# A change to a kernel

A Trainium2 kernel in raw Bass. Each change is traced through the code before it is run; then its result is given, and at the end why.

## The inputs

From the reference program:

~~~python
D_MODEL = 2048
BATCH = 1
SEQ = 256
DEPTH = 1
DEC_BATCH = 8
DEC_SEQ = 4
PAST_LEN = 256
PAGE_SIZE = 128
HEAD_DIM = 128
N_HEADS = D_MODEL // HEAD_DIM
H_A = N_HEADS // 2
H_M = N_HEADS - H_A
W_A = H_A * HEAD_DIM
W_M = H_M * HEAD_DIM
MIX_WIDTH = W_A + W_M
QK_M = 2 * W_M
N_IN = 3 * W_A + H_A + QK_M + 2 * W_M + 2 * H_M
D_FF = 128 * ((8 * D_MODEL // 3 + 127) // 128)
CONV_W = 4
MLSTM_CHUNK = 64
Q_BLOCK = 128
EPS = 1e-6
ATTN_SCALE = HEAD_DIM ** -0.5
kernel_name = 'fox_mlstm_parallel_heads_macaron_step'
~~~

The reference program's inputs, by name, type and shape:

~~~text
x_prompt: float32 [1, 256, 2048]
x_sample: float32 [8, 4, 2048]
cache_k: float32 [1, 20, 128, 8, 128]
cache_v: float32 [1, 20, 128, 8, 128]
cache_logf: float32 [1, 20, 128, 8]
state_conv: float32 [1, 8, 3, 2048]
state_C: float32 [1, 8, 8, 128, 128]
state_n: float32 [1, 8, 8, 128]
state_m: float32 [1, 8, 8]
page_table: int32 [8, 2]
g_ffn1: float32 [1, 2048]
w1_gate: float32 [1, 2048, 5504]
w1_up: float32 [1, 2048, 5504]
w1_down: float32 [1, 5504, 2048]
g_mix: float32 [1, 2048]
w_in: float32 [1, 2048, 7192]
b_fox_f: float32 [1, 8]
b_m_i: float32 [1, 8]
b_m_f: float32 [1, 8]
conv_w: float32 [1, 4, 2048]
conv_b: float32 [1, 2048]
g_q: float32 [1, 128]
g_k: float32 [1, 128]
g_out_a: float32 [1, 8, 128]
g_out_m: float32 [1, 8, 128]
w_out: float32 [1, 2048, 2048]
g_ffn2: float32 [1, 2048]
w2_gate: float32 [1, 2048, 5504]
w2_up: float32 [1, 2048, 5504]
w2_down: float32 [1, 5504, 2048]
~~~

## The kernel

This version passes the check below. Parts that the changes do not touch are left out, as marked.

~~~python
from contextlib import ExitStack
import concourse.bass as bass
from concourse import mybir
from concourse.alu_op_type import AluOpType as ALU
F32 = mybir.dt.float32
F32R = mybir.dt.float32r
I32 = mybir.dt.int32
ACT = mybir.ActivationFunctionType
AX = mybir.AxisListType
P = 128
D = 2048
KD = D // P
TP = 256
NB = 8
TS = 4
SM = NB * TS
T = TP + SM
H = 8
HD = 128
NPG = 2
CHUNK = 23
CW = 4
QK = 2 * H * HD
EPS = 1e-6
SCALE = float(HD) ** -0.5
BIG = 1.0e30
N_IN = 7192
COL_F_A = 3 * H * HD
COL_M = COL_F_A + H
COL_I_M = N_IN - 2 * H
UW = 1024
SLOTS = 4
NBANK = 8
EXT = CW - 1 + TP
EXTS = CW - 1 + TS
EXTW = EXT + NB * EXTS
TT = [(0, P), (1, P), (2, SM)]
class Group:
    def __init__(self, turn, index, nk, real, tiles):
        self.turn, self.index, self.real, self.tiles = turn, index, real, tiles
        self.turns = nk // SLOTS
        self.width = P * len(tiles)
# ... lines 43 to 56 left out
def build(nc, A, O):
# ... lines 58 to 60 left out
    def sem(name):
        if name not in sems:
            sems[name] = ctx.enter_context(nc.semaphore(name))
        return sems[name]
    def area(side):
        scope = ExitStack()
        return scope, lambda name, shape, dt=F32: scope.enter_context(nc.sbuf_tensor(name, shape, dt, side=side))
    def twin(side, alloc, name, shape):
        scope, s_ = area(side)
        with scope:
            rounded = s_(name + "_r", shape, F32R)
        return alloc(name, shape), rounded
    ctx.enter_context(nc.allow_non_contiguous_dma(reason="a few small transposed state vectors"))
    keep, t_ = area("left")
    ctx.enter_context(keep)
    ident, ones = t_("ident", [P, P]), t_("ones", [P, P])
    upper = t_("upper", [P, P])
    neg_upper, neg_ones = t_("neg_upper", [P, P]), t_("neg_ones", [P, P])
# ... lines 79 to 91 left out
    G = t_("G", [P, 3, 3 * H])
    LF = t_("LF", [P, 3, 2 * H])
    pages_sb = t_("pages_sb", [1, NB * NPG], I32)
    X = t_("X", [P, KD, T])
# ... lines 96 to 106 left out
    ps = ctx.enter_context(nc.psum_tensor("ps", [P, NBANK, 512], F32))
    V_FFN, V_MIX, V_CB, V_CW, V_GQ, V_GK, V_GA, V_GM = (0, 32), 16, 48, 64, 128, 129, 130, 138
# ... lines 109 to 112 left out
    def operand_memory(name):
        scope, r_ = area("right")
        with scope:
            return r_(name + "_hi", [P, KD, T], F32R), r_(name + "_lo", [P, KD, T], F32R)
# ... lines 117 to 121 left out
    C = r_("C", [P, 2, NB, HD])
# ... lines 123 to 128 left out
    def swiglu_memory(n):
        scope, l_ = area("left")
        with scope:
            x = x0 if n == 0 else (l_("x1_hi", [P, KD, T], F32R), l_("x1_lo", [P, KD, T], F32R))
            return dict(x=x, hid=(l_(f"hid_hi{n}", [P, CHUNK, T], F32R), l_(f"hid_lo{n}", [P, CHUNK, T], F32R)),
                        gate=l_(f"gate{n}", [P, 4, T]), up=l_(f"up{n}", [P, 4, T]))
    mem = [swiglu_memory(0)]
    scope_mixer, m_ = area("left")
    with scope_mixer:
        ya = m_("ya", [P, H, T])
        scope, l_ = area("left")
        with scope:
# ... lines 141 to 162 left out
            VRING = len(v_page)
# ... lines 164 to 193 left out
    bank_done, banks_free = sem("bank_done"), sem("banks_free")
    small_loaded, pool_const = sem("small_loaded"), sem("pool_const")
    out_stored = sem("out_stored")
    G_A, G_M, G_O = groups["in_a"].index, groups["in_m"].index, groups["out"].index
    def wait_bank(eng, g, turn, gi, b):
        n = len(g.tiles)
        if b < n - 1:
            eng.wait_ge(bank_done, gi * (NBANK - 1) + (b + 1 if b < n - 2 else NBANK - 1))
        else:
            eng.wait_ge(w_used, (turn + g.turns) * 2 + 2)
    X_OP = (mem[0]["x"], (xm_hi, xm_lo), mem[1]["x"])
# ... lines 205 to 212 left out
    def tiles_of(w):
        return w[0].rearrange("(k p) n -> k p n", p=P)
# ... lines 215 to 218 left out
        def load_turn(turn, slots, parts, fresh=False):
            for s in slots:
                if not fresh:
                    sp.wait_ge(w_hi_ready, turn * SLOTS + (s + 1 - SLOTS))
                    sp.wait_ge(w_lo_ready, turn * SLOTS + (s + 1 - SLOTS))
                for c, src in parts(s):
                    sp.dma_start(w_raw[:, s, c:c + src.shape[-1]], src).then_inc(w_loaded[s], 32 // len(parts(s)))
        def load_group(g, turn, unit_src, start=0):
            whole = g.real // SLOTS
            with sp.Fori(start, whole) as kt:
                load_turn(turn + kt, range(SLOTS), lambda s: unit_src(kt * SLOTS + s))
            if whole < g.turns:
                load_turn(turn + whole, range(SLOTS), lambda s: unit_src(min(whole * SLOTS + s, g.real - 1)))
        def load_swiglu(n):
            def gate_up(col, w):
                return lambda k: [(0, wg[n][k, :, bass.ds(col, w)]), (w, wu[n][k, :, bass.ds(col, w)])]
            def down(k0, col):
                return lambda k: [(0, wd[n][k + k0, :, bass.ds(col, UW)])]
# ... lines 237 to 256 left out
        def columns(w, col, n):
            return lambda k: [(0, w[k, :, bass.ds(col, n)])]
# ... lines 259 to 273 left out
        def load_page(cache, p, dst, loaded):
            pid = sp.value_load(pages_sb[0:1, p:p + 1], min_val=0, max_val=cache.shape[1] - 1)
            sp.dma_start(dst, cache[0][bass.ds(pid, 1), :, :, :].rearrange("a s h d -> (a s) (h d)")).then_inc(
                loaded, 16)
        def load_first_pages():
            sp.wait_ge(small_loaded, 16 * 16)
            sp.wait_ge(banks_free, NBANK + G_A * NBANK)
            for p in range(3):
                load_page(A["cache_k"], p, page[:, p, :], sem(f"page_loaded{p}"))
# ... lines 283 to 298 left out
            def load_state(h):
                sp.dma_start(C[:, h % 2, :, :], A["state_C"][0, :, h, :, :].rearrange("b d e -> d b e")).then_inc(
                    sem(f"C_loaded{h % 2}"), 16)
# ... lines 302 to 319 left out
    SUM_QK, SUM_Y = 0, 16
    @block.gpsimd
    def _(pool):
        nc.gpsimd.memset(ones[:, :], 1.0).then_inc(pool_const, 1)
        nc.gpsimd.memset(ident[:, :], 0.0).then_inc(pool_const, 1)
        pool.wait_ge(pool_const, 2)
        nc.gpsimd.affine_select(out=upper[:, :], in_=ones[:, :], compare_op=ALU.is_ge, fill=0.0, base=0,
                                pattern=[[1, P]], channel_multiplier=-1)
        nc.gpsimd.affine_select(out=lower[:, :], in_=ones[:, :], compare_op=ALU.is_ge, fill=0.0, base=0,
                                pattern=[[-1, P]], channel_multiplier=1)
        nc.gpsimd.affine_select(out=block4[:, :].rearrange("p (b t) -> p b t", t=TS),
                                in_=ones[0:SM, 0:SM].rearrange("p (b t) -> p b t", t=TS), compare_op=ALU.is_ge,
                                fill=0.0, base=0, pattern=[[-TS, NB], [0, TS]], channel_multiplier=1)
        nc.gpsimd.affine_select(out=ident[:, :], in_=ident[:, :], compare_op=ALU.not_equal, fill=1.0, base=0,
                                pattern=[[-1, P]], channel_multiplier=1).then_inc(pool_const, 1)
        pool.wait_ge(pool_const, 3)
        nc.gpsimd.affine_select(out=block4[:, :].rearrange("p (b t) -> p b t", t=TS),
                                in_=block4[:, :].rearrange("p (b t) -> p b t", t=TS), compare_op=ALU.is_ge,
                                fill=0.0, base=TS - 1, pattern=[[TS, NB], [0, TS]],
                                channel_multiplier=-1).then_inc(pool_const, 1)
        def small(dst, src):
            pool.dma_start(dst, src).then_inc(small_loaded, 16)
# ... lines 342 to 356 left out
        def store(dst, src):
            pool.dma_start(dst, src).then_inc(out_stored, 16)
# ... lines 359 to 426 left out
    NGRP = {"c": 1, "a": 5, "b": 5}
    EARLY = KD // 2
    @block.scalar
    def _(act):
        def split_hi(turn, slot, width):
            act.wait_ge(w_loaded[slot], turn * 32 + 32)
            if not (isinstance(turn, int) and turn == 0):
                act.wait_ge(w_used, turn * 2 + (slot // 2 + 1))
            nc.scalar.copy(w_hi[:, slot, 0:width], w_raw[:, slot, 0:width]).then_inc(w_hi_ready, 1)
        def split_turns(g, turn, n, after):
            with act.Fori(1, n) as kt:
                for s in range(SLOTS):
                    split_hi(turn + kt, s, g.width)
            split_pair(turn + n, 0, after)
        def split_pair(turn, s, width):
            split_hi(turn, s, width)
            split_hi(turn, s + 1, width)
        def split_groups(g, n, after, last=False):
            split_turns(g, g.turn, n * g.turns, after)
            if not last:
                split_pair(g.turn + n * g.turns, 2, after)
        def square(i, src):
            if i >= 4:
                act.wait_ge(sem("sum_done"), i - 3)
            nc.scalar.activation(sq_ring[i % 4], src, ACT.Square).then_inc(sem("sq_ready"), 1)
        def operand_hi(t, dst):
            act.wait_ge(sem("xn_tmp"), t + 1)
            nc.scalar.copy(dst[:, t, :], xt[:, t % 2, :]).then_inc(sem("xn_hi"), 1)
        def x_hi(i, t):
            x_final(act, i, t)
            gain = (V_FFN[0], V_MIX, V_FFN[1])[i] + t
            nc.scalar.activation(X_OP[i][0][:, t, :], X[:, t, :], ACT.Copy,
                                 scale=vecs[:, gain:gain + 1]).then_inc(sem("xn_hi"), 1)
        def x_square(i, t):
            x_final(act, i, t)
            if t >= 3:
                act.wait_ge(sem("x_added"), (KD - 1) * i + t - 2)
            elif i >= 1:
                act.wait_ge(sem("x_added"), (KD - 1) * i)
            nc.scalar.activation(x_acc if t == 0 else x_sq[t % 2], X[:, t, :], ACT.Square).then_inc(sem("x_squared"), 1)
        def sqrt(i, out, src):
            act.wait_ge(sem("mean_ready"), i + 1)
            nc.scalar.activation(out, src, ACT.Sqrt).then_inc(sem("sqrt_ready"), 1)
# ... lines 470 to 505 left out
                def silus(i):
                    for j in range(len(g.tiles) // 2):
                        act.wait_ge(sem("gate_scaled"), i * 4 + (t0 + j + 1))
                        nc.scalar.activation(gate[:, j, :], gate[:, j, :], ACT.Silu).then_inc(sem("silu_ready"), 1)
# ... lines 510 to 545 left out
        def head_square(j):
            square(SUM_QK + j, (qa if j < H else ka)[:, j % H, :])
        def natural_copy(dst, bank, i, made, name):
            t, half, n = i // 2, i % 2, TT[i // 2][1]
            act.wait_ge(sem(made), i + 1)
            nc.scalar.copy(dst[0:n, t, half * 512:half * 512 + 512], ps[0:n, bank, :]).then_inc(sem(name), 1)
        for i in range(1, 4):
            turn0 = g.turn + i * g.turns
# ... lines 554 to 588 left out
        def p_exp(h):
            act.wait_ge(sem("s_masked"), h + 1)
            b = h % 2
            for q, c0, c1 in ((0, 0, P), (1, P, 384)):
                nc.scalar.activation(Sm[:, b, c0:c1], Sm[:, b, c0:c1], ACT.Exp, bias=nmx[:, b, q:q + 1],
                                     accum_out=den[:, b, q:q + 1]).then_inc(sem("p_exp"), 1)
        def pt_copy(h):
            act.wait_ge(sem("pt_done"), h + 1)
            if h >= 2:
                act.wait_ge(sem("o_done"), h - 1)
            nc.scalar.copy(PT[:, h % 2, :], ps[:, 2 + h % 2, 0:384]).then_inc(sem("pt_ready"), 1)
        def keys_copy(p):
            act.wait_ge(sem("kpT_done"), 2 * p + 1)
            if p >= 2:
                act.wait_ge(sem("sT_done"), p - 1)
            nc.scalar.copy(kpT[:, p % 2, 0:512], ps[:, 5, :]).then_inc(sem("kpT_lo"), 1)
# ... lines 605 to 642 left out
        for b in range(2):
            act.wait_ge(sem("s_all_done"), b + 1)
            nc.scalar.copy(s_all[:, 4 * b:4 * b + 4, :, :], ps[:, 6 + b, 0:384].rearrange(
                "p (h r s) -> p h r s", h=4, r=3)).then_inc(sem("s_all_ready"), 1)
        act.wait_ge(sem("ws_logits"), 1)
        nc.scalar.activation(Ws[:, :, :], Ws[:, :, :], ACT.Exp).then_inc(sem("ws_exp"), 1)
# ... lines 649 to 684 left out
    def _(dve):
        chain = [0]
        def link(ins):
            chain[0] += 1
            ins.then_inc(sem("dve_chain"), 1)
            dve.wait_ge(sem("dve_chain"), chain[0])
        def split_lo(turn, slot, width):
            dve.wait_ge(w_hi_ready, turn * SLOTS + (slot + 1))
            nc.vector.tensor_tensor(w_lo[:, slot, 0:width], w_raw[:, slot, 0:width], w_hi[:, slot, 0:width].bitcast(F32),
                                    ALU.subtract).then_inc(w_lo_ready, 1)
        def split_turns(g, turn, n, after):
            with dve.Fori(1, n) as kt:
                for s in range(SLOTS):
                    split_lo(turn + kt, s, g.width)
            split_pair(turn + n, 0, after)
        def split_pair(turn, s, width):
            split_lo(turn, s, width)
            split_lo(turn, s + 1, width)
# ... lines 703 to 709 left out
        def head_norm(j, x, gain):
            dve.wait_ge(sem("spread_done"), j + 1)
            bank = j % 2 + (6 if j < 2 * H else 1)
            return lambda out: nc.vector.scalar_tensor_tensor(out, x, gain, ps[:, bank, 0:T], ALU.mult, ALU.mult)
        def parts(x, hi, lo):
            link(nc.vector.tensor_copy(hi, x))
            return nc.vector.tensor_tensor(lo, x, hi.bitcast(F32), ALU.subtract)
        def operand_lo(t, dst_hi, dst_lo):
            dve.wait_ge(sem("xn_hi"), 32 + t + 1)
            nc.vector.tensor_tensor(dst_lo[:, t, :], xt[:, t % 2, :], dst_hi[:, t, :].bitcast(F32),
                                    ALU.subtract).then_inc(sem("xn_ready"), 1)
        def x_lo(i, t):
            dve.wait_ge(sem("xn_hi"), (0, 16, 48)[i] + t + 1)
            gain = (V_FFN[0], V_MIX, V_FFN[1])[i] + t
            hi, lo = X_OP[i]
            nc.vector.scalar_tensor_tensor(lo[:, t, :], X[:, t, :], vecs[:, gain:gain + 1], hi[:, t, :].bitcast(F32),
                                           ALU.mult, ALU.subtract).then_inc(sem("xn_ready"), 1)
        def x_add(i, t):
            dve.wait_ge(sem("x_squared"), KD * i + t + 1)
            if t >= 2:
                dve.wait_ge(sem("x_added"), (KD - 1) * i + t - 1)
            if t >= 1:
                nc.vector.tensor_tensor(x_acc, x_acc, x_sq[t % 2], ALU.add).then_inc(sem("x_added"), 1)
# ... lines 733 to 769 left out
        def first_half(g, scale):
            split_turns(g, g.turn, g.turns, UW)
            residual(g, 0, scale)
            split_pair(g.turn + g.turns, 2, UW)
# ... lines 774 to 830 left out
        def residual(g, half, scale):
            for b in range(NBANK):
                wait_bank(dve, g, half * g.turns + g.turn, half + g.index, b)
                x = X[:, half * NBANK + b, :]
                nc.vector.scalar_tensor_tensor(x, ps[:, b, 0:T], scale, x, ALU.mult, ALU.add).then_inc(banks_free, 1)
# ... lines 836 to 838 left out
        nc.vector.memset(G[:, :, :], 0.0)
        dve.wait_ge(pool_const, 4)
        nc.vector.tensor_scalar(neg_upper[:, :], upper[:, :], -1.0, None, ALU.mult)
        for c in (0, 2 * P):
# ... lines 843 to 881 left out
        def gates_to_rows():
            dve.wait_ge(sem("gates_done"), 1)
            nc.vector.tensor_tensor(gates_row[:, :], ps[0:3 * H, 6, 0:T], rsx[0:3 * H, :], ALU.mult).then_inc(
                sem("gates_row_ready"), 1)
        def gates_biased():
            dve.wait_ge(sem("gates_t_done"), 1)
            nc.vector.tensor_tensor(G[:, 0:2, :], ps[:, 7, 0:48].rearrange("p (t g) -> p t g", t=2),
                                    b_gates[:, :].unsqueeze(1).to_broadcast([P, 2, 3 * H]), ALU.add)
            link(nc.vector.tensor_tensor(G[0:SM, 2, :], ps[0:SM, 7, 48:72], b_gates[0:SM, :], ALU.add))
            nc.vector.scalar_tensor_tensor(a, gf, -1.0, gf, ALU.mult, ALU.max).then_inc(sem("abs_ready"), 1)
# ... lines 892 to 898 left out
        def log1p_end():
            for c in range(15, 1, -2):
                link(nc.vector.scalar_tensor_tensor(a, a, 1.0 / c, z, ALU.add, ALU.mult))
            link(nc.vector.scalar_tensor_tensor(e, a, 1.0, e, ALU.add, ALU.mult))
            link(nc.vector.tensor_scalar(z, gf, 0.0, None, ALU.min))
            nc.vector.scalar_tensor_tensor(LF[:, :, :], e, -2.0, z, ALU.mult, ALU.add).then_inc(sem("lf_ready"), 1)
        def head_roots():
            dve.wait_ge(sem("sum_done"), SUM_QK + 2 * H)
            link(rsqrt_mean(2, root, rs[0:H, :, :], xt[0:H, :, :], ps[0:H, 6:8, 0:T], HD))
            parts(root, *root_parts).then_inc(sem("root_ready"), 1)
        def k_norm(h):
            head_norm(h, ka[:, h, :], vecs[:, V_GK:V_GK + 1])(ka[:, h, :]).then_inc(sem("qk_normed"), 1)
        def q_norm(h):
            head_norm(H + h, qa[:, h, :], gq_scaled[:, :])(qa[:, h, :]).then_inc(sem("qk_normed"), 1)
        def c_out():
            dve.wait_ge(sem("c_done"), 1)
            link(nc.vector.tensor_copy(neg_c[:, :], ps[0:H, 6, 0:TP]))
            parts(neg_c[:, :], *neg_c_parts).then_inc(sem("neg_c_ready"), 1)
        def in_a_out(i):
            for b in range(6):
                wait_bank(dve, g, g.turn + i * g.turns, g.index + i, b)
                dst, j = (qa, ka, ya)[(6 * i + b) // H], (6 * i + b) % H
                nc.vector.tensor_tensor(dst[:, j, :], ps[:, b, 0:T], rsx[:, :], ALU.mult).then_inc(
                    banks_free, 1 if b < 5 else 3)
# ... lines 923 to 970 left out
        def o_copy(h):
            dve.wait_ge(sem("o_done"), h + 1)
            nc.vector.tensor_copy(ya[:, h, 0:TP], ps[:, 4, 0:TP]).then_inc(sem("ya_ready"), 1)
        def keys_copy(p):
            dve.wait_ge(sem("kpT_done"), 2 * p + 2)
            if p >= 2:
                dve.wait_ge(sem("sT_done"), p - 1)
            nc.vector.tensor_copy(kpT[:, p % 2, 512:1024], ps[:, 7, :]).then_inc(sem("kpT_hi"), 1)
# ... lines 979 to 1091 left out
                    nc.vector.tensor_tensor(ext[:, j, CW - 1:EXT], ps[:, b, 0:TP], rsx[:, 0:TP], ALU.mult)
                    nc.vector.tensor_tensor(
                        ext[:, j, EXT:EXTW].rearrange("p (b r) -> p b r", r=EXTS)[:, :, CW - 1:EXTS],
                        ps[:, b, TP:T].rearrange("p (b t) -> p b t", t=TS),
                        rsx[:, TP:T].rearrange("p (b t) -> p b t", t=TS), ALU.mult).then_inc(banks_free, 1)
                else:
                    nc.vector.tensor_tensor((vm if i == 2 else om)[:, b, :], ps[:, b, 0:T], rsx[:, :],
                                            ALU.mult).then_inc(banks_free, 1)
            split_pair(g.turn + (i + 1) * g.turns, 2, UW)
            if i < 2:
                dve.wait_ge(banks_free, NBANK + (g.index + i + 1) * NBANK)
                x = ext[:, i * H:(i + 1) * H, :]
                nc.vector.tensor_copy(conv_last[:, i * H:(i + 1) * H, 0:3], x[:, :, EXT - 3:EXT]).then_inc(sem("conv_last"), 1)
                nc.vector.tensor_copy(conv_last[:, i * H:(i + 1) * H, 3:27].rearrange("p j (b r) -> p j b r", r=3),
                                      x[:, :, EXT:EXTW].rearrange("p j (b r) -> p j b r", r=EXTS)[:, :, :, TS:EXTS]
                                      ).then_inc(sem("conv_last"), 1)
        nc.vector.memset(vmn[:, 0:2, :, HD:HD + 1], 1.0).then_inc(sem("vmn_ones"), 1)
        for i in range(6):
            t, half, n = i // 2, i % 2, TT[i // 2][1]
            dve.wait_ge(sem("vmT_done"), i + 1)
            nc.vector.tensor_copy(vmn[0:n, t, 4 * half:4 * half + 4, 0:HD],
                                  ps[0:n, i, :].rearrange("p (h d) -> p h d", h=4)).then_inc(sem("vmn_ready"), 1)
        for b in range(4):
            dve.wait_ge(sem("conv_rows_done"), b + 1)
            nc.vector.tensor_copy(conv_rows[:, b * 512:(b + 1) * 512], ps[0:27, 2 + b, :]).then_inc(sem("conv_rows_ready"), 1)
        dve.wait_ge(sem("nat_done"), 1)
        nc.vector.tensor_copy(nat[:, :, :], ps[:, 1, 0:48].rearrange("p (a h) -> p a h", h=H)).then_inc(sem("nat_ready"), 1)
        dve.wait_ge(sem("s_all_ready"), 2)
        link(nc.vector.tensor_tensor(Ws[:, :, :], s_all[0:SM, :, 1, :], mask4_t[:, :].unsqueeze(1).to_broadcast([SM, H, SM]), ALU.add))
        nc.vector.tensor_tensor(Ws[:, :, :], Ws[:, :, :], nat[0:SM, 2, :].unsqueeze(2).to_broadcast([SM, H, SM]),
                                ALU.add).then_inc(sem("ws_logits"), 1)
        link(nc.vector.tensor_tensor(qw[:, :, :], ext[:, 0:H, TP:T], s_all[:, :, 0, :], ALU.mult))
        nc.vector.tensor_tensor(qn[:, :, :].rearrange("p h (b t) -> p h b t", t=TS),
                                qw[:, :, :].rearrange("p h (b t) -> p h b t", t=TS),
                                n0T[:, :].rearrange("p (b h) -> p h b", h=H).unsqueeze(3).to_broadcast([P, H, NB, TS]),
                                ALU.mult).then_inc(sem("qn_ready"), 1)
        dve.wait_ge(sem("ws_exp"), 1)
        dve.wait_ge(sem("ws_scores"), 1)
        nc.vector.tensor_tensor(Ws[:, :, :], Ws[:, :, :], ps[0:SM, 0, 0:256].rearrange("p (h s) -> p h s", h=H),
                                ALU.mult).then_inc(sem("ws_ready"), 1)
        def queries_by_sequence(h):
            if h == 1:
                dve.wait_ge(sem("dn_summed"), 1)
            if h >= 2:
                dve.wait_ge(sem("qC_done"), h - 1)
            nc.vector.tensor_tensor(
                qw_apart[h % 2][:, :, :].rearrange("p b (g t) -> p b g t", g=NB),
                qw[:, h, :].rearrange("p (g t) -> p g t", g=NB).unsqueeze(1).to_broadcast([P, NB, NB, TS]),
                one_hot[:, :, :].unsqueeze(3).to_broadcast([P, NB, NB, TS]), ALU.mult).then_inc(sem("qw_apart"), 1)
        queries_by_sequence(0)
        for h in range(H):
            b = h % 2
            dve.wait_ge(sem("sm_done"), h + 1)
            nc.vector.tensor_tensor(Wt[:, b, :], ps[:, 1, 0:384], mask_t[:, :], ALU.add).then_inc(sem("e_logits"), 1)
            if h + 1 < H:
                queries_by_sequence(h + 1)
            dve.wait_ge(sem("e_exp"), 2 * (h + 1))
            nc.vector.tensor_tensor(Wt[:, b, :], Wt[:, b, :], ps[:, 0, 0:384], ALU.mult).then_inc(sem("w_ready"), 1)
            dve.wait_ge(sem("C_decayed"), h + 1)
            dve.wait_ge(sem("dC_done"), 2 * (h + 1))
            for c in range(2):
                x = C[:, b, 4 * c:4 * c + 4, :]
                nc.vector.tensor_tensor(x, x, ps[:, 3 + c, :].rearrange("p (b e) -> p b e", b=4), ALU.add).then_inc(sem("C_new"), 1)
            dve.wait_ge(sem("qC_rows"), h + 1)
            nc.vector.tensor_copy(n_new[:, 0, h:h + 1], ps[:, 7, HD:HD + 1])
            w_last = s_all[:, h, 0, :].rearrange("p (b t) -> p b t", t=TS)[:, :, TS - 1]
            link(nc.vector.tensor_tensor(n_new[:, 1:1 + NB, h], w_last, n0T[:, h:NB * H:H], ALU.mult))
            nc.vector.tensor_tensor(n_new[:, 1:1 + NB, h], n_new[:, 1:1 + NB, h], ps[:, 7, 256:256 + NB],
                                    ALU.add).then_inc(sem("n_new_ready"), 1)
            dve.wait_ge(sem("num_done"), h + 1)
            dve.wait_ge(sem("em_ready"), h + 1)
            link(nc.vector.scalar_tensor_tensor(dn[:, b, :], ps[:, 2, TP:512], -1.0, em_all[:, b, :], ALU.mult, ALU.max))
            link(nc.vector.tensor_tensor(dn[:, b, :], ps[:, 2, TP:512], dn[:, b, :], ALU.max))
            link(nc.vector.reciprocal(dn[:, b, :], dn[:, b, :]))
            nc.vector.tensor_tensor(vm[:, h, 0:TP], ps[:, 2, 0:TP], dn[:, b, :], ALU.mult).then_inc(sem("h_ready"), 1)
        dve.wait_ge(sem("qC_added"), H)
        dn_s, den_s = dn[:, 0, :].rearrange("p (h s) -> p h s", h=H), ps[:, 5, 256:512].rearrange("p (h s) -> p h s", h=H)
        link(nc.vector.scalar_tensor_tensor(dn_s, den_s, -1.0, s_all[:, :, 2, :], ALU.mult, ALU.max))
        link(nc.vector.tensor_tensor(dn_s, den_s, dn_s, ALU.max))
        link(nc.vector.reciprocal(dn[:, 0, :], dn[:, 0, :]))
        nc.vector.tensor_tensor(vm[:, :, TP:T], ps[:, 5, 0:256].rearrange("p (h s) -> p h s", h=H),
                                dn[:, 0, :].rearrange("p (h s) -> p h s", h=H), ALU.mult).then_inc(sem("h_ready"), 1)
        dve.wait_ge(sem("nT_done"), 1)
        nc.vector.tensor_copy(n_rows[:, 0, :], ps[0:NB * H, 0, 0:HD]).then_inc(sem("n_rows_ready"), 1)
        nc.vector.tensor_copy(n_rows[0:H, 1, :], ps[0:H, 0, HD:2 * HD]).then_inc(sem("n_rows_ready"), 1)
        for kind in ("C_stored", "Cp_stored"):
            for b in range(2):
                dve.wait_ge(sem(f"{kind}{b}"), 16 * (H // 2))
        dve.wait_ge(sem("sum_done"), SUM_Y + 2 * H)
        link(rsqrt_mean(3, root, rs[0:H, :, :], xt[0:H, :, :], ps[0:H, 1:3, 0:T], HD))
        parts(root, *root_parts).then_inc(sem("root_ready"), 1)
        for j in range(KD + 1):
            if j < KD:
                if j >= 2:
                    dve.wait_ge(sem("xn_ready"), 32 + j - 1)
                src = (ya if j < H else vm)[:, j % H, :]
                gain = vecs[:, (V_GA if j < H else V_GM) + j % H:(V_GA if j < H else V_GM) + j % H + 1]
                if j >= H:
                    dve.wait_ge(sem("gated"), j - H + 1)
                ins = head_norm(2 * H + j, src, gain)(xt[:, j % 2, :])
                ins.then_inc(sem("xn_tmp"), 1)
            if j >= 1:
                operand_lo(j - 1, y_hi, y_lo)
        first_half(groups["out"], 1.0)
        last_half(2, groups["out"], 1.0, groups["gu1c"].width)
        dve.wait_ge(out_stored, 12 * 16)
        swiglu(1)
        for i in range(12):
            if i % 2 == 1:
                dve.wait_ge(sem("y_rows_done"), i + 1)
                t, n = TT[i // 4]
                nc.vector.tensor_copy(y_rows[0:n, t, (i % 4) * 512:(i % 4 + 1) * 512], ps[0:n, i % 4, :]).then_inc(sem("y_rows_ready_v"), 1)
    @block.tensor
    def _(pe):
        mm, tr = nc.tensor.matmul, nc.tensor.transpose
        def turn_products(g, turn0, gi, kt, x_hi, x_lo, first, last, x_ready, between=None):
            for pair in range(2):
                slots = [s for s in (2 * pair, 2 * pair + 1) if not (last and 0 < g.real % SLOTS <= s)]
                pe.wait_ge(w_lo_ready, (turn0 + kt) * SLOTS + (2 * pair + 2))
                pe.wait_ge(x_ready[0], kt * SLOTS + (x_ready[1] + slots[-1] + 1))
                for b, c in enumerate(g.tiles):
                    if first and pair == 0:
                        pe.wait_ge(banks_free, gi * NBANK + (b + 1))
                    out = ps[:, b, 0:T]
                    for s in slots:
                        hi, lo, k = w_hi[:, s, c:c + P], w_lo[:, s, c:c + P], kt * SLOTS + s
                        mm(out, hi, x_hi[:, k, :], start=first and pair == 0 and s == slots[0], stop=False)
                        mm(out, hi, x_lo[:, k, :], start=False, stop=False)
                        ins = mm(out, lo, x_hi[:, k, :], start=False, stop=last and pair == 1 and s == slots[-1])
                    if b == len(g.tiles) - 1:
                        ins.then_inc(w_used, 1)
                    elif last and pair == 1:
                        ins.then_inc(bank_done, 1 if b < len(g.tiles) - 2 else NBANK + 1 - len(g.tiles))
                    if between:
                        between(2 * kt + pair, b)
        def group_products(g, i, x_hi, x_lo, x_ready):
            turn0, gi = i * g.turns + g.turn, i + g.index
            turn_products(g, turn0, gi, 0, x_hi, x_lo, True, False, x_ready)
            with pe.Fori(1, g.turns - 1) as kt:
                turn_products(g, turn0, gi, kt, x_hi, x_lo, False, False, x_ready)
            turn_products(g, turn0, gi, g.turns - 1, x_hi, x_lo, False, True, x_ready)
        def first_group(i, g, x_hi, x_lo, x_ready):
            turn_products(g, g.turn, g.index, 0, x_hi, x_lo, True, False, x_ready)
            with pe.Fori(1, g.turns - 1) as kt:
                turn_products(g, g.turn, g.index, kt, x_hi, x_lo, False, False, x_ready)
            if i == 0:
                pe.wait_ge(small_loaded, 16 * 16)
                tr(ps[:, 6, 0:P], vec_rows[:, 0, :], ident[:, :])
                tr(ps[:, 6, P:P + 18], vec_rows[0:18, 1, :], ident[0:18, 0:18]).then_inc(sem("vecT_done"), 1)
            pe.wait_ge(banks_free, NBANK + g.index * NBANK)
            pe.wait_ge(sem("x_added"), (KD - 1) * (i + 1))
            mm(ps[:, 7, 0:T], ones[:, :], x_acc, start=True, stop=True).then_inc(sem("x_summed"), 1)
            turn_products(g, g.turn, g.index, g.turns - 1, x_hi, x_lo, False, True, x_ready)
        def groups_products(g, count, x_hi, x_lo, x_ready):
            if count == 1:
                group_products(g, 0, x_hi, x_lo, x_ready)
            else:
                with pe.Fori(0, count) as i:
                    group_products(g, i, x_hi, x_lo, x_ready)
        def sums(i, bank, stop_start):
            pe.wait_ge(sem("sq_ready"), i + 1)
            mm(ps[:, bank, 0:T], ones[:, :], sq_ring[i % 4], start=stop_start[0],
               stop=stop_start[1]).then_inc(sem("sum_done"), 1)
        def spread_row(out, h, parts, start=True):
            mm(out, sel[:, h, :], parts[0], start=start, stop=False)
            return mm(out, sel[:, h, :], parts[1], start=False, stop=True)
        def head_sums(i0, bank, heads):
            for j in heads:
                pe.wait_ge(sem("sq_ready"), i0 + j + 1)
                mm(ps[0:H, bank + j // H, 0:T], one_hot[:, j % H, :], sq_ring[(i0 + j) % 4], start=j % H == 0,
                   stop=j % H == H - 1).then_inc(sem("sum_done"), 1)
        def head_spread(bank, used, used0, n):
            pe.wait_ge(sem("root_ready"), n + 1)
            for j in range(2 * H):
                if j >= 2:
                    pe.wait_ge(sem(used), used0 + j - 1)
                spread_row(ps[:, bank + j % 2, 0:T], j % H, [x[:, j // H, :] for x in root_parts]).then_inc(
                    sem("spread_done"), 1)
        def swiglu(n):
            x, hid = mem[n]["x"], mem[n]["hid"]
            xr, hr = (sem("xn_ready"), 48 * n), sem("hid_ready")
            first_group(2 * n, groups[f"gu{n}c"], *x, xr)
            groups_products(groups[f"gu{n}a"], 5, *x, xr)
            groups_products(groups[f"down{n}a"], 2, *hid, (hr, 43 * n))
            groups_products(groups[f"gu{n}b"], 5, *x, xr)
            groups_products(groups[f"down{n}b"], 2, *hid, (hr, 43 * n + CHUNK))
        pe.wait_ge(pool_const, 4)
        pe.wait_ge(sem("g1_loaded"), 16)
        tr(ps[:, 0, 0:KD], g1_rows[:, :], ident[0:KD, 0:KD]).then_inc(sem("g1T_done"), 1)
        for t in range(KD):
            pe.wait_ge(sem(f"x_loaded{t // 8}"), 48)
            if t >= 7:
                pe.wait_ge(sem("xT_copied"), t - 6)
            for r, n in TT:
                ins = tr(ps[:, 1 + t % 7, r * P:r * P + n], x_rows[0:n, r, t * P:(t + 1) * P], ident[0:n, 0:n])
                if t == 0 and r == 0:
                    ins.then_inc(w_used, 2)
            ins.then_inc(sem("xT_done"), 1)
        swiglu(0)
        g = groups["in_a"]
        xr = (sem("xn_ready"), 16)
        first_group(1, g, xm_hi, xm_lo, xr)
        lf = lambda t, kind, n=P: LF[0:n, t, kind * H:(kind + 1) * H]
        def gates():
            pe.wait_ge(sem("w_gates_split"), 1)
            for k in range(KD):
                out = ps[0:3 * H, 6, 0:T]
                mm(out, w_gates_hi[:, k, :], xm_hi[:, k, :], start=k == 0, stop=False)
                mm(out, w_gates_hi[:, k, :], xm_lo[:, k, :], start=False, stop=False)
                ins = mm(out, w_gates_lo[:, k, :], xm_hi[:, k, :], start=False, stop=k == KD - 1)
            ins.then_inc(sem("gates_done"), 1)
        def gates_to_columns():
            pe.wait_ge(sem("gates_row_ready"), 1)
            for t, n in TT:
                ins = tr(ps[0:n, 7, t * 3 * H:(t + 1) * 3 * H], gates_row[:, t * P:t * P + n], ident[0:3 * H, 0:3 * H])
            ins.then_inc(sem("gates_t_done"), 1)
        def k_spread(h):
            if h == 0:
                pe.wait_ge(sem("root_ready"), 1)
            if h >= 2:
                pe.wait_ge(sem("qk_normed"), h - 1)
            spread_row(ps[:, 6 + h % 2, 0:T], h, [x[:, 1, :] for x in root_parts]).then_inc(sem("spread_done"), 1)
        def q_spread(h):
            pe.wait_ge(sem("qk_normed"), H + h - 1)
            if 4 <= h < 6:
                pe.wait_ge(sem("kn_ready"), h + 1)
            spread_row(ps[:, 6 + h % 2, 0:T], h, [x[:, 0, :] for x in root_parts]).then_inc(sem("spread_done"), 1)
        def k_natural(i):
            (t, n), half = TT[i // 2], i % 2
            if i < 2:
                pe.wait_ge(sem("qk_normed"), H + 3 + i)
            else:
                pe.wait_ge(sem("kn_ready"), i - 1)
            for j in range(4):
                ins = tr(ps[0:n, 6 + i % 2, j * P:(j + 1) * P], ka[:, 4 * half + j, t * P:t * P + n], ident[:, :])
            ins.then_inc(sem("kT_done"), 1)
        def c_sums():
            pe.wait_ge(sem("qk_normed"), 2 * H - 1)
            mm(ps[0:H, 6, 0:P], lf(0, 0), neg_upper[:, :], start=True, stop=True)
            mm(ps[0:H, 6, P:TP], lf(0, 0), neg_ones[:, :], start=True, stop=False)
            mm(ps[0:H, 6, P:TP], lf(1, 0), neg_upper[:, :], start=False, stop=True).then_inc(sem("c_done"), 1)
        def beside_g1(step, b):
            if step == 1 and b == 5:
                gates()
            if step == 2 and b == 5:
                gates_to_columns()
            if step >= 5 and b == 5:
                head_sums(SUM_QK, 6, range(2 * step - 10, 2 * step - 8))
        def beside_g2(step, b):
            if step == 0 and b == 5:
                pe.wait_ge(sem("lf_ready"), 1)
            if 2 <= step <= 4 and b == 5:
                head_sums(SUM_QK, 6, range(2 * step + 2, 2 * step + 4))
        def beside_g3(step, b):
            if step == 0 and b == 5:
                head_sums(SUM_QK, 6, range(12, 2 * H))
            if step == 3:
                k_spread(b)
            if step == 4 and b < 2:
                k_spread(6 + b)
            if step == 4 and b >= 2:
                q_spread(b - 2)
            if step == 5:
                k_natural(b)
            if step == 6 and b < 4:
                q_spread(4 + b)
            if step == 6 and b == 4:
                c_sums()
        for i, beside in ((1, beside_g1), (2, beside_g2), (3, beside_g3)):
            for kt in range(g.turns):
                turn_products(g, g.turn + i * g.turns, g.index + i, kt, xm_hi, xm_lo, kt == 0, kt == g.turns - 1, xr, beside)
        pe.wait_ge(banks_free, NBANK + G_M * NBANK)
        def natural(src, bank0, made, read=None):
            for i in range(6):
                (t, n), half = TT[i // 2], i % 2
                if read:
                    pe.wait_ge(sem(read), i + 1)
                for j in range(4):
                    ins = tr(ps[0:n, bank0 + i, j * P:(j + 1) * P], src(4 * half + j, t * P, n), ident[:, :])
                ins.then_inc(sem(made), 1)
        pe.wait_ge(sem("neg_c_ready"), 1)
        natural(lambda h, c, n: ya[:, h, c:c + n], 2, "vT_done")
        pe.wait_ge(sem("vn_ready"), 6)
        def scores(h):
            if h >= 2:
                pe.wait_ge(sem("s_masked"), h - 1)
            for q, c0, c1 in ((0, 0, P), (1, P, 384)):
                out, n = ps[:, h % 2, c0:c1], c1 - c0
                mm(out, qa[:, h, q * P:(q + 1) * P], ka[:, h, 0:n], start=True, stop=False)
                ins = spread_row(out, h, [x[:, 0:n] for x in neg_c_parts], start=False)
            ins.then_inc(sem("s_done"), 1)
        def probs_t(h):
            pe.wait_ge(sem("p_ready"), h + 1)
            if h >= 2:
                pe.wait_ge(sem("pt_ready"), h - 1)
            for c in range(3):
                ins = tr(ps[:, 2 + h % 2, c * P:(c + 1) * P], Sm[:, h % 2, c * P:(c + 1) * P], ident[:, :])
            ins.then_inc(sem("pt_done"), 1)
        def values(h):
            pe.wait_ge(sem("pt_ready"), h + 1)
            if h >= 1:
                pe.wait_ge(sem("ya_ready"), h)
            mm(ps[:, 4, 0:TP], vn[:, 0, h * HD:(h + 1) * HD], PT[:, h % 2, 0:TP], start=True, stop=True)
            mm(ps[:, 4, P:TP], vn[:, 1, h * HD:(h + 1) * HD], PT[:, h % 2, TP:384], start=False, stop=True,
               skip_group_check=True).then_inc(sem("o_done"), 1)
        def keys_t(p):
            pe.wait_ge(sem(f"page_loaded{p % 3}"), 16 * (p // 3 + 1))
            if p >= 1:
                pe.wait_ge(sem("kpT_lo"), p)
                pe.wait_ge(sem("kpT_hi"), p)
            for half in range(2):
                for i in range(4):
                    c = (4 * half + i) * HD
                    ins = tr(ps[:, 5 + 2 * half, i * P:(i + 1) * P], page[:, p % 3, c:c + HD], ident[:, :])
                ins.then_inc(sem("kpT_done"), 1)
        def page_scores(p):
            b, c = p // NPG, p % NPG
            pe.wait_ge(sem("kpT_lo"), p + 1)
            pe.wait_ge(sem("kpT_hi"), p + 1)
            pe.wait_ge(sem("qz_ready"), b + 1)
            for h in range(H):
                r, col = h % 4 * SM, h // 4 * 256 + c * P
                ins = mm(ps[r:r + SM, 6, col:col + P], qz[:, b % 2, h * SM:(h + 1) * SM],
                         kpT[:, p % 2, h * HD:(h + 1) * HD], start=p == 0 and h < 4,
                         stop=True, skip_group_check=True)
            ins.then_inc(sem("sT_done"), 1)
        scores(0)
        for h in range(H):
            keys_t(2 * h)
            if h + 1 < H:
                scores(h + 1)
            page_scores(2 * h)
            probs_t(h)
            keys_t(2 * h + 1)
            if h >= 1:
                values(h - 1)
            page_scores(2 * h + 1)
        values(H - 1)
        for h in range(H):
            r = h % 4 * SM
            ins = mm(ps[r:r + SM, 5, h // 4 * SM:(h // 4 + 1) * SM], qa[:, h, TP:T], ka[:, h, TP:T], start=h < 4,
                     stop=True, skip_group_check=True)
        ins.then_inc(sem("sT_done"), 1)
        pe.wait_ge(sem("nl_ready"), 1)
        add = dict(start=False, stop=True, skip_group_check=True)
        for g2 in range(2):
            r = slice(g2 * P, (g2 + 1) * P)
            o0, o1 = ps[:, 6, g2 * 256:g2 * 256 + P], ps[:, 6, g2 * 256 + P:(g2 + 1) * 256]
            mm(o0, nl_past[:, 0, r], upper[:, :], **add)
            mm(o1, nl_past[:, 0, r], ones[:, :], **add)
            mm(o1, nl_past[:, 1, r], upper[:, :], **add)
        for g2 in range(2):
            r = slice(g2 * P, (g2 + 1) * P)
            o2 = ps[:, 5, g2 * SM:(g2 + 1) * SM]
            mm(o2, nl_past[:, 0, r], ones[:, 0:SM], **add)
            mm(o2, nl_past[:, 1, r], ones[:, 0:SM], **add)
            mm(o2, nl_new[:, r], upper4[:, :], **add)
            ins = mm(o2, spread[:, :], mask4_q[:, :], **add)
        ins.then_inc(sem("sample_logits"), 1)
        for g2 in range(2):
            pe.wait_ge(sem("sample_p"), g2 + 1)
            tr(ps[:, 0, g2 * P:(g2 + 1) * P], Ps[:, g2, 0:P], ident[:, :])
            tr(ps[:, 0, 256 + g2 * P:256 + (g2 + 1) * P], Ps[:, g2, P:2 * P], ident[:, :])
            ins = tr(ps[0:SM, 1, g2 * P:(g2 + 1) * P], Ps[:, g2, 2 * P:T], ident[:, :])
        ins.then_inc(sem("sample_pT"), 1)
        pe.wait_ge(sem("sample_pT_ready"), 2)
        for h in range(H):
            r = h % 4 * SM
            mm(ps[r:r + SM, 2, h // 4 * HD:(h // 4 + 1) * HD], PTn[:, h * SM:(h + 1) * SM],
               vn[0:SM, 2, h * HD:(h + 1) * HD], start=h < 4, stop=True, skip_group_check=True)
        for p in range(NB * NPG):
            pe.wait_ge(sem(f"v_loaded{p % VRING}"), 16 * (p // VRING + 1))
            pe.wait_ge(sem("pz_ready"), p + 1)
            for h in range(H):
                r = h % 4 * SM
                ins = mm(ps[r:r + SM, 2, h // 4 * HD:(h // 4 + 1) * HD], pz[:, p % 4, h * SM:(h + 1) * SM],
                         v_page[p % VRING][:, h * HD:(h + 1) * HD], **add)
            ins.then_inc(sem("sample_pv"), 1)
        pe.wait_ge(sem("out_rows_ready"), 1)
        for g2 in range(2):
            ins = tr(ps[:, 1, g2 * P:(g2 + 1) * P], out_rows[:, g2 * HD:(g2 + 1) * HD], ident[:, :])
        ins.then_inc(sem("sample_oT"), 1)
        gi_ = lambda t, n=P: G[0:n, t, 2 * H:3 * H]
        for bank, up, one, up4 in ((3, neg_upper, neg_ones, neg_upper4), (4, upper, ones, upper4)):
            for t in range(2):
                o = ps[0:H, bank, t * P:(t + 1) * P]
                if bank == 3:
                    mm(o, gi_(t), ident[:, :], start=True, stop=False)
                if t == 1:
                    mm(o, lf(0, 1), one[:, :], start=bank == 4, stop=False)
                mm(o, lf(t, 1), up[:, :], start=bank == 4 and t == 0, stop=True)
            o = ps[0:H, bank, TP:T]
            if bank == 3:
                mm(o, gi_(2, SM), ident[0:SM, 0:SM], start=True, stop=False)
            mm(o, lf(2, 1, SM), up4[:, :], start=bank == 4, stop=True).then_inc(sem("rows_done"), 1)
        pe.wait_ge(sem("state_loaded"), 3 * 16)
        tr(ps[:, 0, 0:NB * H], n_rows[:, 0, :], ident[0:NB * H, 0:NB * H]).then_inc(sem("edges_done"), 1)
        for j in range(2 * H):
            ins = tr(ps[:, 5, j * 24:(j + 1) * 24], conv_rows[0:24, j * P:(j + 1) * P], ident[0:24, 0:24])
        ins.then_inc(sem("edges_done"), 1)
        pe.wait_ge(sem("ext_edges"), 2)
        pe.wait_ge(sem("ya_ready"), H + 1)
        groups_products(groups["in_m"], 4, xm_hi, xm_lo, (sem("xn_ready"), 16))
        pe.wait_ge(banks_free, NBANK + G_O * NBANK)
        pe.wait_ge(sem("s_rows_ready"), 1)
        for b in range(2):
            for j in range(4):
                ins = mm(ps[:, 6 + b, j * 96:(j + 1) * 96], sel[:, 4 * b + j, :].bitcast(F32), s_rows[:, :, :], start=True, stop=True)
            ins.then_inc(sem("s_all_done"), 1)
        natural(lambda h, c, n: vm[:, h, c:c + n], 0, "vmT_done")
        pe.wait_ge(sem("km_ready"), H)
        natural(lambda h, c, n: ext[:, H + h, c:c + n], 0, "kmT_done", "vmn_ready")
        pe.wait_ge(sem("kmn_ready"), 6)
        for j in range(2 * H):
            ins = tr(ps[0:27, 2 + j // 4, (j % 4) * P:(j % 4 + 1) * P], conv_last[:, j, :], ident[:, :])
            if j % 4 == 3:
                ins.then_inc(sem("conv_rows_done"), 1)
        pe.wait_ge(sem("rows_exp"), 3)
        for a, row in enumerate((r_row, ws_row)):
            for t, n in TT:
                ins = tr(ps[0:n, 1, (3 * a + t) * H:(3 * a + t + 1) * H], row[:, t * P:t * P + n], ident[0:H, 0:H])
        ins.then_inc(sem("nat_done"), 1)
        for h in range(H):
            ins = mm(ps[0:SM, 0, h * SM:(h + 1) * SM], ext[:, H + h, TP:T], ext[:, h, TP:T], start=True, stop=True)
        ins.then_inc(sem("ws_scores"), 1)
        pe.wait_ge(sem("conv_rows_ready"), 4)
        pe.wait_ge(sem("qn_ready"), 1)
        pe.wait_ge(sem("ws_ready"), 1)
        add = dict(start=False, skip_group_check=True)
        mm(ps[:, 5, 256:512], ones[:, :], qn[:, :, :], start=True, stop=True)
        mm(ps[:, 5, 256:512], ones[0:SM, :], Ws[:, :, :], stop=True, **add).then_inc(sem("dn_summed"), 1)
        for h in range(H):
            mm(ps[:, 5, h * SM:(h + 1) * SM], vmn[0:SM, 2, h, 0:HD], Ws[:, h, :], stop=True, **add)
        pe.wait_ge(sem("nat_ready"), 1)
        pe.wait_ge(sem("s_all_ready"), 2)
        pe.wait_ge(sem("rows_split"), 1)
        def add_qC(h):
            pe.wait_ge(sem("qC_rows"), h + 1)
            mm(ps[:, 5, h * SM:(h + 1) * SM], n_rows[0:SM, h % 2, :], ident[0:SM, 0:SM], stop=True,
               **add).then_inc(sem("qC_added"), 1)
        for h in range(H):
            hd = slice(h * HD, (h + 1) * HD)
            k_, q_ = ext[:, H + h, :], ext[:, h, :]
            if h >= 1:
                pe.wait_ge(sem("w_ready"), h)
            mm(ps[:, 0, 0:TP], k_[:, 0:P], q_[:, 0:TP], start=True, stop=True)
            mm(ps[:, 0, TP:384], k_[:, P:TP], q_[:, P:TP], start=True, stop=True)
            spread_row(ps[:, 1, 0:TP], h, [x[:, 0:TP] for x in nR_parts])
            spread_row(ps[:, 1, TP:384], h, [x[:, P:TP] for x in nR_parts]).then_inc(sem("sm_done"), 1)
            if h >= 1:
                pe.wait_ge(sem("em_ready"), h)
            spread_row(ps[:, 6, 0:TP], h, [x[:, 0:TP] for x in em_parts]).then_inc(sem("em_done"), 1)
            if h >= 1:
                add_qC(h - 1)
            if h == 0:
                pe.wait_ge(sem("kw_ready"), 3)
            pe.wait_ge(sem("v_seq_ready"), h + 1)
            if h == 0:
                pe.wait_ge(sem("vmn_ones"), 1)
            if h >= 1:
                pe.wait_ge(sem("C_new"), 2 * h)
            for c in range(2):
                mm(ps[:, 3 + c, :], kmn[0:SM, 2, hd], v_seq[:, 4 * c:4 * c + 4, :], start=True,
                   stop=True).then_inc(sem("dC_done"), 1)
            pe.wait_ge(sem(f"C_loaded{h % 2}"), 16 * (h // 2 + 1))
            pe.wait_ge(sem("qw_apart"), h + 1)
            if h >= 1:
                pe.wait_ge(sem("Cp_ready"), h)
                pe.wait_ge(sem("n_new_ready"), h)
            for b in range(NB):
                ins = mm(ps[0:SM, 7, TP + NB:TP + NB + HD], qw_apart[h % 2][:, b, :], C[:, h % 2, b, :], start=b == 0, stop=b == NB - 1)
            ins.then_inc(sem("qC_done"), 1)
            mm(ps[:, 7, 0:HD + 1], kmn[:, 0, hd], vmn[:, 0, h, :], start=True, stop=False)
            mm(ps[:, 7, 0:HD + 1], kmn[:, 1, hd], vmn[:, 1, h, :], start=False, stop=True)
            mm(ps[:, 7, 256:256 + NB], kmn[0:SM, 2, hd], block4[:, 0:SM:TS], start=True, stop=True).then_inc(
                sem("Cp_done"), 1)
            pe.wait_ge(sem("w_ready"), h + 1)
            if h >= 1:
                pe.wait_ge(sem("h_ready"), h)
            W = Wt[:, h % 2, :]
            mm(ps[:, 2, 0:TP], vmn[:, 0, h, 0:HD], W[:, 0:TP], start=True, stop=True)
            mm(ps[:, 2, P:TP], vmn[:, 1, h, 0:HD], W[:, TP:384], stop=True, **add)
            mm(ps[:, 2, TP:512], ones[:, :], W[:, 0:TP], stop=True, **add)
            mm(ps[:, 2, TP + P:512], ones[:, :], W[:, TP:384], stop=True, **add).then_inc(sem("num_done"), 1)
        add_qC(H - 1)
        pe.wait_ge(sem("n_new_ready"), H)
        tr(ps[0:NB * H, 0, 0:HD], n_new[:, 1:1 + NB, :].rearrange("p b h -> p (b h)"), ident[:, :])
        tr(ps[0:H, 0, HD:2 * HD], n_new[:, 0, :], ident[:, :]).then_inc(sem("nT_done"), 1)
        head_sums(SUM_Y, 1, range(0, H))
        pe.wait_ge(sem("h_ready"), H + 1)
        head_sums(SUM_Y, 1, range(H, 2 * H))
        head_spread(1, "xn_tmp", 0, 1)
        pe.wait_ge(sem("xn_tmp"), KD)
        pe.wait_ge(sem("n_rows_ready"), 2)
        groups_products(groups["out"], 2, y_hi, y_lo, (sem("xn_ready"), 32))
        swiglu(1)
        pe.wait_ge(banks_free, NBANK + n_groups * NBANK)
        for i in range(12):
            t, n = TT[i // 4]
            if i >= 4:
                pe.wait_ge(sem("y_rows_ready" if i % 2 == 0 else "y_rows_ready_v"), (i - 4) // 2 + 1)
            for j in range(4):
                ins = tr(ps[0:n, i % 4, j * P:(j + 1) * P], X[:, (i % 4) * 4 + j, t * P:t * P + n], ident[:, :])
            ins.then_inc(sem("y_rows_done"), 1)
    ctx.close()
_OUTS = [("y_prompt", (1, TP, D)), ("y_sample", (NB, TS, D)), ("k_prompt", (1, 1, TP, H, HD)),
         ("v_prompt", (1, 1, TP, H, HD)), ("logf_prompt", (1, 1, TP, H)), ("conv_prompt", (1, 1, CW - 1, QK)),
         ("C_prompt", (1, 1, H, HD, HD)), ("n_prompt", (1, 1, H, HD)), ("m_prompt", (1, 1, H)),
         ("k_sample", (1, NB, TS, H, HD)), ("v_sample", (1, NB, TS, H, HD)), ("logf_sample", (1, NB, TS, H)),
         ("conv_sample", (1, NB, CW - 1, QK)), ("C_sample", (1, NB, H, HD, HD)), ("n_sample", (1, NB, H, HD)),
         ("m_sample", (1, NB, H))]
def kernel(**inputs):
    import numpy as _np
    import concourse.bacc as _bacc
    from concourse.bass_utils import run_bass_kernel_spmd as _run
    nc = _bacc.Bacc("TRN2", target_bir_lowering=False, num_devices=1)
    arrays, A, O = {}, {}, {}
    for name, value in inputs.items():
        a = _np.ascontiguousarray(value)
        arrays[f"in_{name}"] = a
        A[name] = nc.dram_tensor(f"in_{name}", a.shape, mybir.dt.from_np(a.dtype), kind="ExternalInput").ap()
    for name, shape in _OUTS:
        O[name] = nc.dram_tensor(f"out_{name}", shape, F32, kind="ExternalOutput").ap()
    build(nc, A, O)
    r = _run(nc, [arrays], core_ids=[0])
    return tuple(r.results[0][f"out_{name}"] for name, _ in _OUTS)
~~~

## The check

Each version is built for the chip and then run in the instruction-level simulator with its race detector on. The run must end, and the outputs must be finite and agree with the reference within bounds. A version can fail by a data race, a semaphore race, a deadlock, NaN or inf, wrong values, a read of memory that it has not written, or a refusal by the build. The simulator fills memory that was never written with NaN and refuses most reads of bytes that still belong to an earlier tile.

## Change 1, to the kernel above

~~~diff
--- before.py
+++ after.py
@@ -1204,6 +1204,9 @@
     @block.tensor
     def _(pe):
         mm, tr = nc.tensor.matmul, nc.tensor.transpose
+        def keep_busy(bank, n):
+            for _ in range(n):
+                mm(ps[:, bank, 0:P], ones[:, :], ones[:, :], start=True, stop=True)
         def turn_products(g, turn0, gi, kt, x_hi, x_lo, first, last, x_ready, between=None):
             for pair in range(2):
                 slots = [s for s in (2 * pair, 2 * pair + 1) if not (last and 0 < g.real % SLOTS <= s)]
@@ -1275,13 +1278,17 @@
             groups_products(groups[f"down{n}a"], 2, *hid, (hr, 43 * n))
             groups_products(groups[f"gu{n}b"], 5, *x, xr)
             groups_products(groups[f"down{n}b"], 2, *hid, (hr, 43 * n + CHUNK))
+        pe.wait_ge(pool_const, 1)
+        keep_busy(7, 12)
         pe.wait_ge(pool_const, 4)
         pe.wait_ge(sem("g1_loaded"), 16)
         tr(ps[:, 0, 0:KD], g1_rows[:, :], ident[0:KD, 0:KD]).then_inc(sem("g1T_done"), 1)
+        keep_busy(7, 32)
         for t in range(KD):
             pe.wait_ge(sem(f"x_loaded{t // 8}"), 48)
             if t >= 7:
                 pe.wait_ge(sem("xT_copied"), t - 6)
+                keep_busy(0, 1)
             for r, n in TT:
                 ins = tr(ps[:, 1 + t % 7, r * P:r * P + n], x_rows[0:n, r, t * P:(t + 1) * P], ident[0:n, 0:n])
                 if t == 0 and r == 0:
@@ -1448,6 +1455,7 @@
             mm(o2, nl_new[:, r], upper4[:, :], **add)
             ins = mm(o2, spread[:, :], mask4_q[:, :], **add)
         ins.then_inc(sem("sample_logits"), 1)
+        keep_busy(7, 24)
         for g2 in range(2):
             pe.wait_ge(sem("sample_p"), g2 + 1)
             tr(ps[:, 0, g2 * P:(g2 + 1) * P], Ps[:, g2, 0:P], ident[:, :])
@@ -1467,6 +1475,7 @@
                 ins = mm(ps[r:r + SM, 2, h // 4 * HD:(h // 4 + 1) * HD], pz[:, p % 4, h * SM:(h + 1) * SM],
                          v_page[p % VRING][:, h * HD:(h + 1) * HD], **add)
             ins.then_inc(sem("sample_pv"), 1)
+            keep_busy(7, 2)
         pe.wait_ge(sem("out_rows_ready"), 1)
         for g2 in range(2):
             ins = tr(ps[:, 1, g2 * P:(g2 + 1) * P], out_rows[:, g2 * HD:(g2 + 1) * HD], ident[:, :])
@@ -1489,6 +1498,7 @@
         for j in range(2 * H):
             ins = tr(ps[:, 5, j * 24:(j + 1) * 24], conv_rows[0:24, j * P:(j + 1) * P], ident[0:24, 0:24])
         ins.then_inc(sem("edges_done"), 1)
+        keep_busy(7, 32)
         pe.wait_ge(sem("ext_edges"), 2)
         pe.wait_ge(sem("ya_ready"), H + 1)
         groups_products(groups["in_m"], 4, xm_hi, xm_lo, (sem("xn_ready"), 16))
@@ -1514,6 +1524,7 @@
         for h in range(H):
             ins = mm(ps[0:SM, 0, h * SM:(h + 1) * SM], ext[:, H + h, TP:T], ext[:, h, TP:T], start=True, stop=True)
         ins.then_inc(sem("ws_scores"), 1)
+        keep_busy(7, 48)
         pe.wait_ge(sem("conv_rows_ready"), 4)
         pe.wait_ge(sem("qn_ready"), 1)
         pe.wait_ge(sem("ws_ready"), 1)
@@ -1580,6 +1591,7 @@
         head_sums(SUM_Y, 1, range(0, H))
         pe.wait_ge(sem("h_ready"), H + 1)
         head_sums(SUM_Y, 1, range(H, 2 * H))
+        keep_busy(7, 64)
         head_spread(1, "xn_tmp", 0, 1)
         pe.wait_ge(sem("xn_tmp"), KD)
         pe.wait_ge(sem("n_rows_ready"), 2)
~~~

### Trace

1. Hunks in order.
 - New `keep_busy(bank, n)`: n fp32 matmuls of `ones` by `ones` into `ps[:, bank, 0:P]`, with no wait and no increment.
 - `wait_ge(pool_const, 1)`, then bank 7 ×12.
 - Bank 7 ×32 after `g1T_done`.
 - Bank 0 ×1 for each t ≥ 7 of the input transposes.
 - Bank 7 ×24 after `sample_logits`.
 - Bank 7 ×2 per page, 16 pages.
 - Bank 7 ×32 after `edges_done`.
 - Bank 7 ×48 after `ws_scores`.
 - Bank 7 ×64 after the last `head_sums`.

2. Operand legality. `ones` is `[P, P]` F32 in SBUF, and the output is 128 fp32 columns, inside one 2 KiB bank. Each matmul starts and stops its own group. The name `_` of the loop shadows nothing that is used.

3. Is `ones` written before the first read? `memset(ones).then_inc(pool_const, 1)` is followed by `memset(ident).then_inc(pool_const, 1)`. Could ident's increment satisfy the wait for 1? The GpSimd queue is FIFO on one engine, and an instruction's increment fires when all eight cores are done with it; a core reaches the second memset only after its share of the first. So value 1 implies `ones` is complete.

4. Opening uses of bank 7. The first tenant of bank 7 is `1 + t % 7` at t = 6, issued later by the same PE, whose matmuls complete in program order. Nothing reads bank 7 before `xT_done`. Closed.

5. Bank 0 in the loop, t = 7: the PE waits for `xT_copied` ≥ 1, then overwrites columns 0:128, where `ps[:, 0, 0:KD]` held the transposed gains. Has their reader finished? It sits in lines left out, so whether `xT_copied` follows it cannot be settled. At t = 15 the same question stands. Open.

6. Bank 7 after `sample_logits`. Its last tenant is `keys_t(15)`, read by the DVE `keys_copy` from `ps[:, 7, :]`. `page_scores(15)` already waited for `kpT_hi` ≥ 16, so that read is over. The page loop (p = 0, 8, 15) writes bank 7 while sampling uses banks 0, 1, 2. After `edges_done` the neighbours are banks 3, 4, 0 and 5, and `in_m` later overwrites bank 7 from PE with start set. No reader of bank 7 is printed there.

7. Bank 7 ×48 after `ws_scores`. Who used bank 7 last? PE wrote `ps[:, 6 + b, j * 96:(j + 1) * 96]` for b = 1, columns 0:384, giving `s_all_done` = 2. ACT reads it with `nc.scalar.copy(s_all[:, 4 * b:4 * b + 4, :, :], ps[:, 6 + b, 0:384]...)` and increments `s_all_ready`. The old code's next write to bank 7 is in the head loop, below `pe.wait_ge(sem("s_all_ready"), 2)`. The new matmuls stand above that wait, and above the `ws_ready` wait too.

8. Does any earlier PE wait cover the ACT read? The waits between `s_all_done` and `keep_busy` are `km_ready` 8, `vmn_ready`, `kmn_ready` 6 and `rows_exp` 3.
 - `vmn_ready`: DVE copies that precede its own `s_all_ready` wait. Not covering.
 - `kmn_ready`: the evacuation of the `kmT_done` banks is not among the printed DVE lines between `vmn_ready` and the `conv_rows_done` wait, and GpSimd cannot read PSUM, so it falls to ACT. Could it follow the s_all copy there? ACT's next printed line after that copy is `act.wait_ge(sem("ws_logits"), 1)`. DVE gives `ws_logits` only after `conv_rows_done`, which PE gives only after `kmn_ready` 6. Placing these copies later would deadlock the passing version, so they precede the s_all copy on ACT.
 - `rows_exp`: an Exp is ACT work, and the same argument holds through `nat_done`. It too comes before.
 - `km_ready`: needed before `kmT_done`, hence before the kmn copies, so it cannot depend on the later s_all copy.

9. Nothing therefore orders the ACT read of `ps[:, 7, 0:384]` before the PE write of `ps[:, 7, 0:128]`. After `kmn_ready` 6 ACT still has two copies to do while PE runs a short series of transposes and eight small matmuls. The Trainium skill says a TensorE write and a ScalarE read of one bank and quadrant at once are a collision, not arbitrated. If PE wins outright, `s_all` for head 4 takes 128.0 in its first 96 columns, and head 5 in part.

10. Bank 7 ×64 at the end. `n_new_ready` 8 covers the DVE reads of `ps[:, 7, ...]`, and `qC_rows` 8 the sample rows. The prompt-state reader signals `Cp_ready`; PE waits for it only up to 7 (`h` at h = 7). Whether `sq_ready` follows the eighth read is in lines left out. A second suspicion, open.

11. Weighing. Steps 3, 4 and 6 close on printed lines; steps 5 and 10 depend on unseen ones. Step 9 is a missing order irrespective of timing: the matmuls into bank 7 were put ahead of the `s_all_ready` wait that protects the ACT copy. Wrong values would be a consequence on some schedules, but the race detector should object to the unordered pair first. The forecast is a data race on PSUM bank 7.

Verdict before the run: it fails with a data race (chance of passing: 5 in 100).

### Result

The version failed with a data race.

~~~text
PsumBankConflict: PSUM bank conflict (core 0): PE WRITE(ps) and the earlier Activation READ(ps) both use PSUM bank 7, partitions 0-31, and nothing orders them: the earlier instruction is Activation instruction #630 and engine PE is only synchronized with Activation instructions through #628.
Prior Instruction I-3328 : ACT TensorCopy wait:S[s_all_done]>=2 out=[dt.float32@s_all_set+384:[[768, 128], [1, 384]]] in=[dt.float32@ps_set+3584:[[4096, 128], [1, 384]]]  update:S[s_all_ready]++1
Current Instruction I-11675 :  PE Matmult out=[dt.float32@ps_set+3584:[[4096, 128], [1, 128]]] in=[dt.float32@ones_set:[[128, 128], [1, 128]], dt.float32@ones_set:[[128, 128], [1, 128]]] start_tensor_calc=True stop_tensor_calc=True tile_size=(128, 128) tile_position=(0, 0) 
~~~

## Trying a fix

Steps 7 to 9 found this: I-11675 is `keep_busy(7, 48)`, I-3328 the copy giving `s_all_ready` 2; PE is synchronized only through #628, not #630. That wait must come first. Step 10's doubt about `Cp_ready` 8 is likely real, so the last filler moves to bank 3.

~~~diff
--- before.py
+++ after.py
@@ -1525,4 +1525,5 @@
             ins = mm(ps[0:SM, 0, h * SM:(h + 1) * SM], ext[:, H + h, TP:T], ext[:, h, TP:T], start=True, stop=True)
         ins.then_inc(sem("ws_scores"), 1)
+        pe.wait_ge(sem("s_all_ready"), 2)
         keep_busy(7, 48)
         pe.wait_ge(sem("conv_rows_ready"), 4)
@@ -1592,5 +1593,5 @@
         pe.wait_ge(sem("h_ready"), H + 1)
         head_sums(SUM_Y, 1, range(H, 2 * H))
-        keep_busy(7, 64)
+        keep_busy(3, 64)
         head_spread(1, "xn_tmp", 0, 1)
         pe.wait_ge(sem("xn_tmp"), KD)
~~~

The added wait orders both copies before the filler. It adds no cycle, since the later `ws_ready` wait already depends on `s_all_ready` 2 and PE increments nothing in between. Bank 3's last printed DVE read precedes `n_new_ready` 8 on that engine, which PE has awaited; the `out` group later restarts the bank. The remaining risk is a bank 3 reader in left-out lines or another unordered pair further on. Chance of passing: 90 in 100.

The patched version passed the check.

The pass confirms that the added wait orders the ACT copy before the filler; nothing was run on a chip. It cures the reported pair and gives up any overlap of `keep_busy(7, 48)` with that copy. The first run stopped before `keep_busy(7, 64)`: "likely real" in the cause is a guess at left-out lines, and the move to bank 3 may be unneeded.

## Why change 1 failed

The deciding rule is in the Trainium skill's page on PSUM: a TensorE write and a ScalarE read of one bank and quadrant must be ordered. Before the change, the next PE write to bank 7 came after the waits for `qn_ready`, which DVE gives only after its own `s_all_ready` wait, and for `s_all_ready` 2 itself. That page says the hardware does not arbitrate: it raises an error, and colliding reads mostly get wrong data. On a chip the change could therefore end in that error or in wrong values; it was not run there.

The trace in hindsight. The forecast was right. Steps 7 to 9 decided it, and they hold: 128 columns cover the 96 of head 4 and 32 of head 5.

Step 8 placed the unseen kmn and row work on ACT before the s_all copy by inference; the message is consistent with that. Step 5's doubt about bank 0 rested on left-out lines. The patched version keeps `keep_busy(0, 1)`, and the checker found no fault in it; the lines that would show the order are left out. Step 10's doubt about the eighth `Cp_ready` stays open, since the patched version no longer writes bank 7 there.

To carry over. When filler matmuls are added into a PSUM bank, find the last read or write of that bank by another engine in the quadrants that the filler writes. Check that the waits above the filler, directly or through other semaphores, order it after that access has completed; a wait that stands only above the next original write is not enough.
